# A change to a kernel

A Trainium2 kernel in Tile. Each change is traced through the code before it is run; then its result is given, and at the end why.

## The inputs

From the reference program:

~~~python
D_MODEL = 1024
BATCH = 1
SEQ = 1024
DEPTH = 2
D_INNER = 2 * D_MODEL
D_MLSTM = D_INNER // 2
D_RET = D_INNER - D_MLSTM
N_HEADS_MLSTM = 4
N_HEADS_RET = 4
HD_M = D_MLSTM // N_HEADS_MLSTM
HD_R = D_RET // N_HEADS_RET
CONV_K = 4
CHUNK = 64
EPS = 1e-6
ROPE_BASE = 10000.0
D_IN_PROJ = 5 * D_MLSTM + 2 * N_HEADS_MLSTM + 4 * D_RET
kernel_name = 'hybrid_mlstm_retention_parallel_heads'
_drawn_inputs = setup_inputs
def setup_inputs(seed: int = 0) -> dict:
    key = jax.random.key(seed)
    ks = jax.random.split(key, 16)
    f32 = jnp.float32
    x = jax.random.normal(ks[0], (BATCH, SEQ, D_MODEL), f32)
    c = jax.random.normal(ks[1], (BATCH, D_MODEL), f32)
    offset = jax.random.randint(ks[2], (BATCH, 1), 0, 4096, dtype=jnp.int32)
    positions = offset + jnp.arange(SEQ, dtype=jnp.int32)[None, :]
    w_ada = jax.random.normal(ks[3], (DEPTH, D_MODEL, 3 * D_MODEL), f32) * (0.5 * D_MODEL ** -0.5)
    b_ada = jax.random.normal(ks[4], (DEPTH, 3 * D_MODEL), f32) * 0.02
    norm_g = 1.0 + 0.02 * jax.random.normal(ks[5], (DEPTH, D_MODEL), f32)
    w_in = jax.random.normal(ks[6], (DEPTH, D_MODEL, D_IN_PROJ), f32) * (D_MODEL ** -0.5)
    conv_w = jax.random.normal(ks[7], (DEPTH, CONV_K, 2 * D_MLSTM), f32) * (CONV_K ** -0.5)
    conv_b = jax.random.normal(ks[8], (DEPTH, 2 * D_MLSTM), f32) * 0.02
    b_igate = jax.random.normal(ks[9], (DEPTH, N_HEADS_MLSTM), f32) * 0.1
    b_fgate = (jnp.linspace(3.0, 6.0, N_HEADS_MLSTM, dtype=f32)[None, :]
               + 0.1 * jax.random.normal(ks[10], (DEPTH, N_HEADS_MLSTM), f32))
    gn_m = 1.0 + 0.02 * jax.random.normal(ks[11], (DEPTH, D_MLSTM), f32)
    gn_r = 1.0 + 0.02 * jax.random.normal(ks[12], (DEPTH, D_RET), f32)
    w_out = jax.random.normal(ks[13], (DEPTH, D_INNER, D_MODEL), f32) * (D_INNER ** -0.5)
    final_g = 1.0 + 0.02 * jax.random.normal(ks[14], (D_MODEL,), f32)
    return {'x': x, 'c': c, 'positions': positions, 'w_ada': w_ada, 'b_ada': b_ada,
            'norm_g': norm_g, 'w_in': w_in, 'conv_w': conv_w, 'conv_b': conv_b,
            'b_igate': b_igate, 'b_fgate': b_fgate, 'gn_m': gn_m, 'gn_r': gn_r,
            'w_out': w_out, 'final_g': final_g}
def setup_inputs(seed=0):
    import zlib
    import numpy as np
    out = dict(_drawn_inputs(seed))
    spreads = {}
    factors = {'norm_g': 6.316,
     'conv_b': 64.0,
     'b_igate': 200.0,
     'gn_m': 22.254,
     'gn_r': 8.0,
     'final_g': 24.489}
    for name, (base, spread) in spreads.items():
        noise = np.random.default_rng([zlib.crc32(name.encode()), seed]).standard_normal(out[name].shape)
        drawn = base * np.exp(spread * noise) if base else spread * noise
        out[name] = __import__('jax').numpy.asarray(drawn.astype(out[name].dtype))
    for name, factor in factors.items():
        out[name] = (out[name] * factor).astype(out[name].dtype)
    return out
~~~

## The kernel

This version passes the check below. Parts that the changes do not touch are left out, as marked.

~~~python
import math
from contextlib import ExitStack
import numpy as np
import concourse.bass as bass
import concourse.tile as tile
from concourse import mybir
from concourse.masks import make_identity
from concourse._compat import with_exitstack
F32 = mybir.dt.float32
F32R = mybir.dt.float32r
I32 = mybir.dt.int32
AF = mybir.ActivationFunctionType
ALU = mybir.AluOpType
PSUM = bass.MemoryType.PSUM
DRAM = bass.MemoryType.DRAM
P = 128
D = 1024
T = 1024
DEPTH = 2
HD = 256
NH = 4
KT = D // P
HALF = 512
CH = 256
NCH = T // CH
EPS = 1e-6
OFF_MQ, OFF_MK, OFF_MV, OFF_MO, OFF_MZ, OFF_I = 0, 1024, 2048, 3072, 4096, 5120
OFF_RQ, OFF_RK, OFF_RV, OFF_RZ = 5128, 6152, 7176, 8200
MAG_Q = 1.5 * 2.0 ** 17
MAG_I = 1.5 * 2.0 ** 23
BIG = 1e30
WHOLE = (0, 3)
def place(t):
    return t % 2 if t // 2 in WHOLE else 0
def span(j):
    return CH if j in WHOLE else P
GAMMA = [1.0 - 2.0 ** (-5.0 - h) for h in range(NH)]
C_FREQ = 0
C_GS = 1
C_EPS = 9
N_CONST = 17
def shape_constants():
    c = np.zeros((P, N_CONST), np.float32)
    step = np.arange(128, dtype=np.float32) * (np.float32(1.0) / np.float32(127.0))
    c[:, C_FREQ] = np.float32(1.0) / (10000.0 ** step.astype(np.float64)).astype(np.float32)
    p = np.arange(P, dtype=np.float64)
    for h in range(NH):
        for tt in range(2):
            c[:, C_GS + 2 * h + tt] = GAMMA[h] ** (-(p + 128 * tt))
            c[:, C_EPS + 2 * h + tt] = EPS * 256.0 * GAMMA[h] ** (-2.0 * (p + 128 * tt))
    return c
def two_pi_split():
    c = 1.0 / (2.0 * math.pi)
    def top(v):
        m, e = math.frexp(v)
        return math.ldexp(round(m * 4096.0) / 4096.0, e)
    c1 = top(c)
    c2 = top(c - c1)
    return c1, c2, float(np.float32(c - c1 - c2))
@with_exitstack
def tile_hybrid_trunk(ctx, tc, x, xt, c, positions, w_ada, b_ada, norm_g, w_in, conv_w, conv_b,
                      b_igate, b_fgate, gn_m, gn_r, w_out, final_g, consts, out):
    nc = tc.nc
    V, A, G, PE, Q = nc.vector, nc.scalar, nc.gpsimd, nc.tensor, nc.sync
    x = x[0]
    out = out[0]
    cst = ctx.enter_context(tc.tile_pool(name="cst", bufs=1))
    big = ctx.enter_context(tc.tile_pool(name="big", bufs=62))
    wrk = ctx.enter_context(tc.tile_pool(name="wrk", bufs=2))
    dpool = ctx.enter_context(tc.tile_pool(name="dram", bufs=1, space=DRAM))
    pp = ctx.enter_context(tc.tile_pool(name="pp", bufs=4, space=PSUM))
    pa = ctx.enter_context(tc.tile_pool(name="pa", bufs=4, space=PSUM))
    uid = [0]
    def nm(s):
        uid[0] += 1
        return f"{s}_{uid[0]}"
    def bt(dt=F32, n=512):
        return big.tile([P, n], dt, tag="b", name=nm("b"))
    def wt(tag, n, bufs, dt=F32):
        return wrk.tile([P, n], dt, tag=tag, bufs=bufs, name=nm(tag))
    def ps_a():
        return pa.tile([P, 512], F32, tag="a", name=nm("pa"))
    def ps_p():
        return pp.tile([P, 512], F32, tag="p", name=nm("pp"))
    def f(ap):
        return ap.bitcast(F32)
    clock = [0]
    pending = []
    def launch(gen, delay=0):
        uid[0] += 1
        pending.append([clock[0] + delay, uid[0], gen])
    def tick():
        clock[0] += 1
        while True:
            due = [p for p in pending if p[0] <= clock[0]]
            if not due:
                return
            p = min(due, key=lambda q: (q[0], q[1]))
            try:
                p[0] = clock[0] + next(p[2])
            except StopIteration:
                pending.remove(p)
    def drain():
        while pending:
            tick()
    def run_units(gen):
        for _ in gen:
            tick()
    def mm3(o, lt, rt, start, stop):
        PE.matmul(o, lt[0], rt[0], start=start, stop=False)
        PE.matmul(o, lt[0], rt[1], start=False, stop=False)
        PE.matmul(o, lt[1], rt[0], start=False, stop=stop)
    ident = cst.tile([P, P], F32, tag="ident", name="ident")
    make_identity(nc, ident)
    ones = cst.tile([P, 1], F32, tag="ones", name="ones")
    V.memset(ones, 1.0)
    mhalf = cst.tile([P, 4], F32, tag="mhalf", name="mhalf")
    V.memset(mhalf, -0.5)
    rmask = cst.tile([P, 384], F32, tag="rmask", name="rmask")
    V.memset(rmask, 1.0)
    ones_r = cst.tile([P, P], F32R, tag="ones_r", name="ones_r")
# ... lines 122 to 124 left out
    kc = cst.tile([P, N_CONST], F32, tag="kc", name="kc")
    Q.dma_start(kc, consts)
    xdr = [dpool.tile([D, HALF], F32, name=f"xdr{i}") for i in range(2)]
    ndr = [[[dpool.tile([8, 32, HALF], F32, name=f"ndr{l}_{h}_{i}") for i in range(2)] for h in range(8)]
           for l in range(DEPTH)]
    gdr = [[[[dpool.tile([P, HALF], F32, name=f"gdr{l}_{h}_{m}_{i}") for i in range(2)] for m in range(2)]
            for h in range(8)] for l in range(DEPTH)]
    kdr = [[[dpool.tile([HD, HALF], F32, name=f"kdr{l}_{h}_{i}") for i in range(2)] for h in range(8)]
           for l in range(DEPTH)]
    mdr = [dpool.tile([NH, T], F32, name=f"mdr{l}") for l in range(DEPTH)]
    cols = [None, None]
    gsh = [cst.tile([P, 2, KT], F32, tag=f"gsh{l}", name=f"gsh{l}") for l in range(DEPTH)]
    def load_ada_rows(l):
        rows = wt("rows", P, 2)
        Q.dma_start(rows[0:8, :], norm_g[l].rearrange("(r c) -> r c", c=P))
        Q.dma_start(rows[8:32, :], b_ada[l].rearrange("(r c) -> r c", c=P))
        return rows
    def load_head_rows(l):
        rows = wt("rows", P, 2)
        Q.dma_start(rows[0:16, :], conv_b[l].rearrange("(r c) -> r c", c=P))
        Q.dma_start(rows[16:80, :], conv_w[l].rearrange("t (r c) -> (t r) c", c=P))
        Q.dma_start(rows[80:88, :], gn_m[l].rearrange("(r c) -> r c", c=P))
        Q.dma_start(rows[88:96, :], gn_r[l].rearrange("(r c) -> r c", c=P))
        bg = cst.tile([P, 1], F32, tag=f"bg{l}", name=f"bg{l}")
        Q.dma_start(bg[0:4, :], b_fgate[l].unsqueeze(1))
        Q.dma_start(bg[32:36, :], b_igate[l].unsqueeze(1))
        return rows, bg
    def ada_cols(l, rows):
        cl = cst.tile([P, P], F32, tag=f"cols{l}", name=f"cols{l}")
        bg = None
        pt = ps_a()
        PE.transpose(pt[:, 0:32], rows[0:32, :], ident[0:32, 0:32])
        V.tensor_copy(cl[:, 0:8], pt[:, 0:8])
        V.tensor_copy(cl[:, 104:128], pt[:, 8:32])
        cols[l] = (cl, bg)
    def head_cols(l, rb):
        rows, bg = rb
        cl = cols[l][0]
        pt = ps_a()
        PE.transpose(pt[:, 0:96], rows[0:96, :], ident[0:96, 0:96])
        V.tensor_copy(cl[:, 8:88], pt[:, 0:80])
        V.tensor_scalar(cl[:, 88:96], pt[:, 80:88], 0.25, None, ALU.mult)
        V.tensor_scalar(cl[:, 96:104], pt[:, 88:96], 0.5, None, ALU.mult)
        cols[l] = (cl, bg)
    def gn_col(l, h, ct):
        return cols[l][0][:, 88 + 2 * h + ct:89 + 2 * h + ct]
    cact = cst.tile([P, KT], F32, tag="cact", name="cact")
    cth = cst.tile([P, KT], F32, tag="cth", name="cth")
    def load_cact(crow):
        pt = ps_a()
        PE.transpose(pt[:, 0:8], crow[0:8, :], ident[0:8, 0:8])
        A.activation(cth, pt[:, 0:8], AF.Tanh, scale=0.5)
        V.scalar_tensor_tensor(cact, cth, 1.0, pt[:, 0:8], ALU.add, ALU.mult)
        V.tensor_scalar(cact, cact, 0.5, None, ALU.mult)
    def finish_gsh(l, k, n, psh, psc):
        cl = cols[l][0]
        V.tensor_tensor(gsh[l][:, 1, k:k + n], psh, cl[:, 104 + k:104 + k + n], ALU.add)
        t1 = wt("sm1", 4, 2)[:, 0:n]
        V.scalar_tensor_tensor(t1, psc, 1.0, cl[:, 112 + k:112 + k + n], ALU.add, ALU.add)
        V.tensor_tensor(gsh[l][:, 0, k:k + n], t1, cl[:, k:k + n], ALU.mult)
    def ada_load(l, g):
        raws = []
        for kk in range(KT):
            raw = bt()
            Q.dma_start(raw.rearrange("p (w c) -> p w c", w=2),
                        w_ada[l, kk * P:(kk + 1) * P].rearrange("p (w c) -> p w c", c=D)[:, 0:2, g * 256:(g + 1) * 256])
            raws.append(raw)
        return raws
    def ada_group(raws, acc, kks):
        for kk in kks:
            if kk == 0:
                V.tensor_scalar(acc, raws[0], cact[:, 0:1], None, ALU.mult)
            else:
                V.scalar_tensor_tensor(acc, raws[kk], cact[:, kk:kk + 1], acc, ALU.mult, ALU.add)
    def ada_sums(l, g, acc, pt):
        for which in range(2):
            for i in range(2):
                PE.matmul(pt[:, 4 * g + 2 * which + i:4 * g + 2 * which + i + 1],
                          acc[:, which * 256 + i * P:which * 256 + (i + 1) * P], ones, start=True, stop=True)
# ... lines 204 to 219 left out
        for half in range(2):
# ... lines 221 to 231 left out
    def gate_rows(l, res):
        for half in range(2):
            accs = []
            yield from ada_rows(l, 2 * D + half * 512, accs)
            brow = wt("th", 512, 5)
            Q.dma_start(brow[0:1, :], b_ada[l, 2 * D + half * 512:2 * D + (half + 1) * 512].unsqueeze(0))
            yield 1
            acc = accs[0]
            V.tensor_tensor(acc[0:1, :], acc[0:1, :], brow[0:1, :], ALU.add)
            yield 1
            a2 = (wt("wH", 512, 6, F32R), wt("wL", 512, 6, F32R))
            split_to(a2, acc)
            yield 2
            pt = ps_a()
            for i in range(2):
                PE.matmul(pt, ones_r, a2[i], start=i == 0, stop=i == 1)
            g = bt()
            V.tensor_copy(g, pt)
            res.append(g)
    def gate_cols(l, gcol):
        for half in range(2):
            accs = []
            yield from ada_rows(l, 2 * D + half * 512, accs)
            yield 2
            pt = ps_a()
            for i in range(4):
                PE.matmul(pt[:, i:i + 1], accs[0][:, i * P:(i + 1) * P], ones, start=True, stop=True)
            V.tensor_tensor(gcol[:, 4 * half:4 * half + 4], pt[:, 0:4],
                            cols[l][0][:, 120 + 4 * half:124 + 4 * half], ALU.add)
            yield 1
    def norm_scale(xt, sst, ccs=(0, 1), act_rows=(), rows=range(4)):
        for tt in rows:
            for cc in ccs:
                if tt in act_rows:
                    A.activation(xt[tt][cc], xt[tt][cc], AF.Copy, scale=sst[tt])
                else:
                    V.tensor_scalar(xt[tt][cc], xt[tt][cc], sst[tt], None, ALU.mult)
    def norm_transpose(xt, k):
        pt = ps_a()
        for tt in range(4):
            PE.transpose(pt[:, tt * P:(tt + 1) * P], xt[tt][k // 4][:, (k % 4) * P:(k % 4 + 1) * P], ident)
        return pt
    def norm_evac(l, pt, k, on_act=False):
        hf = wt("acc", 512, 4)
        if on_act:
            A.activation(hf, pt, AF.Identity, scale=gsh[l][:, 0, k:k + 1], bias=gsh[l][:, 1, k:k + 1])
        else:
            V.tensor_scalar(hf, pt, gsh[l][:, 0, k:k + 1], gsh[l][:, 1, k:k + 1], ALU.mult, ALU.add)
        return hf
    def load_w_raw(src, c0, n):
        kk = 512 // n
        raws = []
        for p in range(KT // kk):
            raw = wt("raw", 512, 4)
            Q.dma_start(raw.rearrange("p (a b) -> p a b", a=kk),
                        src[p * kk * P:(p + 1) * kk * P, c0:c0 + n].rearrange("(a p) b -> p a b", p=P))
            raws.append(raw)
            yield raw
    def split_w(raw, n, eng=G):
        wH, wL = wt("wH", 512, 6, F32R), wt("wL", 512, 6, F32R)
        split_to((wH, wL), raw, eng)
        return [(wH[:, a * n:(a + 1) * n], wL[:, a * n:(a + 1) * n]) for a in range(512 // n)]
    def load_w(src, c0, n):
        res = []
        for raw in load_w_raw(src, c0, n):
            res += split_w(raw, n)
        return res
    def half_block(pt, w, hT, half, k0, k1):
        for k in range(k0, k1):
            mm3(pt, w[k], hT[k][half], k == 0, k == KT - 1)
    def proj_units(w, hT, evac):
        for half in range(2):
            pt = ps_p()
            for k0 in (0, 4):
                half_block(pt, w, hT, half, k0, k0 + 4)
                if k0:
                    evac(half, pt)
                yield
    rdr = [[dpool.tile([P, HALF], F32, name=f"rdr{i}{j}") for i in range(2)] for j in range(2)]
    def rotary_tables():
        c1, c2, c3 = two_pi_split()
        tiles = [wt("g", 512, 6) for _ in range(3)]
        ang, turn, tmp, rnd, a1, pos = (t[:, i * CH:(i + 1) * CH] for t in tiles for i in range(2))
        a2 = ang
        for n in range(4):
            i, cs = n // 2, slice((n % 2) * CH, (n % 2 + 1) * CH)
            Q.dma_start(pos.bitcast(I32), positions[0:1, n * CH:(n + 1) * CH].to_broadcast([P, CH]))
            yield 2
            V.tensor_copy(ang, pos.bitcast(I32))
            V.tensor_scalar(ang, ang, kc[:, C_FREQ:C_FREQ + 1], None, ALU.mult)
            V.tensor_copy(a1.bitcast(F32R), ang)
            yield 1
            V.tensor_tensor(a2, ang, a1, ALU.subtract)
            V.tensor_scalar(turn, a1, c3, None, ALU.mult)
            yield 1
            V.scalar_tensor_tensor(turn, a2, c3, turn, ALU.mult, ALU.add)
            V.scalar_tensor_tensor(turn, a2, c2, turn, ALU.mult, ALU.add)
            yield 1
            for src, cc in ((a1, c2), (a2, c1), (a1, c1)):
                V.tensor_scalar(tmp, src, cc, None, ALU.mult)
                V.tensor_scalar(rnd, tmp, MAG_I, -MAG_I, ALU.add, ALU.add)
                yield 1
                V.tensor_tensor(tmp, tmp, rnd, ALU.subtract)
                V.tensor_tensor(turn, turn, tmp, ALU.add)
                yield 1
            parts = ((1, 0.0, tmp), (0, 0.25, a1))
            for which, sh, dst in parts:
                if sh:
                    V.tensor_scalar(turn, turn, sh, None, ALU.add)
                V.tensor_scalar(rnd, turn, MAG_I, -MAG_I, ALU.add, ALU.add)
                V.tensor_tensor(dst, turn, rnd, ALU.subtract)
                yield 1
                V.tensor_scalar(dst, dst, 0.49999994, -0.49999994, ALU.min, ALU.max)
            yield 2
            for which, sh, dst in parts:
                Q.dma_start(rdr[which][i][:, cs], dst)
            yield 2
    def v0_gates(l):
        gr = wt("wgr", KT * 8, 1)
        Q.dma_start(gr.rearrange("p (k g) -> p k g", k=KT),
                    w_in[l, :, OFF_I:OFF_I + 8].rearrange("(k p) g -> p k g", p=P))
        return gr
    def v0_raw(l, k):
        raw = wt("raw", 512, 4)[:, 0:HD]
        Q.dma_start(raw, w_in[l, k * P:(k + 1) * P, OFF_MV:OFF_MV + HD])
        return raw
    def v0_split(gr, raw, k):
        wH, wL = bt(F32R, HD + 8), bt(F32R, HD + 8)
        split_to((wH[:, HD:], wL[:, HD:]), gr[:, k * 8:(k + 1) * 8])
        split_to((wH[:, 0:HD], wL[:, 0:HD]), raw)
        return wH, wL
    def load_v0(l):
        gr = v0_gates(l)
        return [v0_split(gr, v0_raw(l, k), k) for k in range(KT)]
    def v0_units(l, w, hT, vraw, pgs):
        g8 = wt("g8", 8 * 36, 1)
        V.memset(g8, 0.0)
        for t in range(8):
# ... lines 370 to 373 left out
            for k in range(KT):
                hH, hL = hT[k][t // 4]
                mm3(pt[:, 0:HD + 8], (hH[:, ts], hL[:, ts]), w[k], k == 0, k == KT - 1)
            A.copy(vraw[t // 2][:, (t % 2) * HD:(t % 2 + 1) * HD], pt[:, 0:HD])
            V.tensor_copy(g8[:, 36 * t:36 * t + 4], pt[:, HD + 4:HD + 8])
            V.tensor_copy(g8[:, 36 * t + 32:36 * t + 36], pt[:, HD:HD + 4])
            yield
        for half in range(2):
            pg = ps_a()
            for i in range(4):
                t = half * 4 + i
                PE.transpose(pg[0:36, i * P:(i + 1) * P], g8[:, 36 * t:36 * t + 36], ident)
            pgs.append(pg)
    def gate_chain(l, pgs, gt):
        bg = cols[l][1]
        COL = wt("COL", 8 * 16, 1)
# ... lines 390 to 394 left out
        for half in range(2):
# ... lines 396 to 404 left out
        for half in range(2):
# ... lines 406 to 408 left out
        for half in range(2):
# ... lines 410 to 439 left out
        for half in range(2):
            T4 = T4s[half]
            pt = ps_a()
            for i in range(4):
                PE.transpose(pt[:, i * P:(i + 1) * P], T4[:, i * P:(i + 1) * P], ident)
            V.tensor_copy(C4[:, half * 4:(half + 1) * 4],
                          pt.rearrange("p (t k h) -> p t k h", t=4, k=4)[:, :, :, 0:4])
        ME = wt("ME", 32, 1)
# ... lines 448 to 474 left out
    def z_evac(res, m, store=None):
        def evac(half, pz):
            th = wt("th", 512, 5)
            A.activation(th, pz, AF.Tanh, scale=0.5)
            g = wt("g", 512, 6)
            V.scalar_tensor_tensor(g, th, 1.0, pz, ALU.add, ALU.mult)
            res[m][half] = g
            if store is not None:
                Q.dma_start(store[m][half], g)
        return evac
    def o_evac(res, m, store):
        def evac(half, po):
            th = wt("th", 512, 5)
            A.activation(th, po, AF.Tanh, scale=0.5)
            V.scalar_tensor_tensor(res[m][half], th, 1.0, res[m][half], ALU.add, ALU.mult)
            Q.dma_start(store[m][half], res[m][half])
        return evac
    def zcol(hg, m):
        return (OFF_MZ if hg < 4 else OFF_RZ) + (hg % 4) * HD + m * P
    def ocol(hg, m):
        return OFF_MO + hg * HD + m * P
    def gate_path(l, hg, hT, res, m0=0, m1=2, z0=True):
        for m in range(m0, m1):
            if m or z0:
                w = load_w(w_in[l], zcol(hg, m), P)
                yield from proj_units(w, hT, z_evac(res, m, None if hg < 4 else gdr[l][hg]))
            if hg < 4:
                w = load_w(w_in[l], ocol(hg, m), P)
                yield from proj_units(w, hT, o_evac(res, m, gdr[l][hg]))
    def v_path(l, hg, hT, gt, vs):
        h, ml = hg % 4, hg < 4
        w = load_w(w_in[l], (OFF_MV if ml else OFF_RV) + h * HD, HD)
        for half in range(2):
            for jj in range(2):
                j = half * 2 + jj
                pt = ps_p()
                for tt in range(2):
                    o = pt[:, tt * HD:(tt + 1) * HD]
                    ts = slice(jj * CH + tt * P, jj * CH + (tt + 1) * P)
                    for k in range(KT):
                        mm3(o, (hT[k][half][0][:, ts], hT[k][half][1][:, ts]), w[k], k == 0, k == KT - 1)
                    if tt == 0:
                        yield
                vs.append(v_split(hg, gt, pt, j))
                yield
    def v_split(hg, gt, src, j):
        h, ml = hg % 4, hg < 4
        vH, vL = bt(F32R, 516), bt(F32R, 516)
        vH3 = vH.rearrange("p (a b) -> p a b", a=2)
        vL3 = vL.rearrange("p (a b) -> p a b", a=2)
        for tt in range(2):
            o = src[:, tt * HD:(tt + 1) * HD]
            if ml:
                s = gt["eul4"][:, h, 2 * j + tt, 0:1]
            else:
                s = kc[:, C_GS + 2 * h + place(2 * j + tt):C_GS + 2 * h + place(2 * j + tt) + 1]
            A.activation(vH3[:, tt, 0:HD], o, AF.Copy, scale=s)
            V.scalar_tensor_tensor(vL3[:, tt, 0:HD], o, s, f(vH3[:, tt, 0:HD]), ALU.mult, ALU.subtract)
        if ml:
            for dst, src in ((vH3, gt["eH"]), (vL3, gt["eL"])):
                V.tensor_copy(dst[:, :, HD:HD + 2],
                              f(src.rearrange("p (h t o) -> p h t o", h=4, o=2)[:, h, 2 * j:2 * j + 2, :]))
        return vH3, vL3
    def v0_splits(gt, vraw, vs):
        for j in range(NCH):
            vs.append(v_split(0, gt, vraw[j], j))
            yield 1
    def split_to(dst, src, eng=G):
        A.copy(dst[0], src)
        eng.tensor_tensor(dst[1], src, f(dst[0]), ALU.subtract)
    def q_split(src, res, half):
        for jj in range(2):
            q2 = bt(F32R)
            split_to((q2[:, 0:CH], q2[:, CH:2 * CH]), src[:, jj * CH:(jj + 1) * CH])
            res[half * 2 + jj] = q2
    def conv_silu(l, hg, which, m, half, pt, halo):
# ... lines 551 to 565 left out
    def k_store(src, l, hg, m, half):
        zt = wt("th", 512, 5)
        n = HALF - half * CH
        a = n // P
        V.transpose(zt[:, 0:n].rearrange("p (b a c) -> p a b c", a=a, c=32),
                    src[:, 0:n].rearrange("p (a b c) -> p a b c", a=a, c=32))
        Q.dma_start(kdr[l][hg][half][m * P:(m + 1) * P, 0:n], zt[:, 0:n])
    def k_rows(l, hg, j, kt, gt):
        h, ml = hg % 4, hg < 4
        half = j // 2
        a = 2 if half else 4
# ... lines 577 to 584 left out
        kt[j] = (kH.rearrange("p (a b) -> p a b", a=2), kL.rearrange("p (a b) -> p a b", a=2))
        if ml:
            for tt in range(2):
                s = gt["we"][:, h, 2 * j + tt:2 * j + tt + 1]
# ... lines 589 to 597 left out
    def qk_ml(l, hg, which, hT, gt, kt, res):
        for m in range(2):
            w = load_w(w_in[l], (OFF_MK if which else OFF_MQ) + hg * HD + m * P, P)
            halo = wt("halo", 3, 2)
            def evac(half, pt):
                acc = conv_silu(l, hg, which, m, half, pt, halo)
                if not which:
                    q_split(acc, res[m], half)
                    return
                t2 = (bt(F32R), bt(F32R))
                split_to(t2, acc)
                res[m][half] = t2
                k_store(acc, l, hg, m, half)
                if m:
                    for j in ((0, 1), (2,))[half]:
                        launch(k_rows(l, hg, j, kt, gt), 1)
            yield from proj_units(w, hT, evac)
    def qk_ret(l, h, which, hT, kt, res, cosT, sinT):
        base = (OFF_RK if which else OFF_RQ) + h * HD
        su = []
        def evac0(half, p0):
            s, u = wt("acc", 512, 4), wt("acc", 512, 4)
            V.tensor_tensor(s, p0, cosT[half], ALU.mult)
            V.tensor_tensor(u, p0, sinT[half], ALU.mult)
            su.append((s, u))
        def evac1(half, p1):
# ... lines 624 to 629 left out
            for m, src in ((0, s), (1, u)):
# ... lines 631 to 633 left out
                t2 = (bt(F32R), bt(F32R))
                split_to(t2, src)
                res[m][half] = t2
                k_store(src, l, h + 4, m, half)
            if which:
                for j in ((0, 1), (2,))[half]:
                    launch(k_rows(l, h + 4, j, kt, None), 1)
        w = load_w(w_in[l], base, P)
        yield from proj_units(w, hT, evac0)
        w = load_w(w_in[l], base + P, P)
        yield from proj_units(w, hT, evac1)
    def load_rotary(rot):
        for which in range(2):
            for i in range(2):
                t = wt("dm", 512, 2) if which == 0 else wt("nd", 516, 1) if i == 0 else wt("kw", 512, 1)
                Q.dma_start(t[:, 0:HALF], rdr[which][i])
                A.activation(t[:, 0:HALF], t[:, 0:HALF], AF.Sin, scale=2.0 * math.pi)
                rot[which].append(t[:, 0:HALF])
    def attention(l, hg, gt, qT, kT, kt, vs, gp, rot):
        h, ml = hg % 4, hg < 4
        W = HD + 2 if ml else HD
        sds = [None] * NCH
        nrm = [None] * NCH
        st = {"state": None, "cf": None}
        dms = {}
        def dm_load(j):
            if ml and j < NCH:
                dm = dms[j] = wt("dm", 512, 2)[:, 0:384]
                Q.dma_start(dm[:, 0:256], mdr[l][h:h + 1, j * CH:(j + 1) * CH].to_broadcast([P, CH]))
                if j in WHOLE:
                    Q.dma_start(dm[:, 256:384], mdr[l][h:h + 1, j * CH + P:(j + 1) * CH].to_broadcast([P, P]))
        def dm_make(j):
            if ml and j < NCH:
                dm = dms[j]
                for tt, (a, b) in enumerate(((0, 256), (256, 384)) if j in WHOLE else ((0, 128), (128, 256))):
                    G.affine_select(dm[:, a:b], dm[:, a:b], [[1, b - a]], ALU.is_ge, BIG, base=0, channel_multiplier=-1)
                    A.activation(dm[:, a:b], dm[:, a:b], AF.Exp, scale=-1.0, bias=gt["C4"][:, 2 * j + tt, 0, h:h + 1])
        def diagonal(pd, j, tt):
            o = (j % 2) * CH + tt * P
            for dt in range(2):
                kk = kT[dt][j // 2]
                qd = qT[dt][j].rearrange("p (a b) -> p a b", a=2)[:, :, tt * P:(tt + 1) * P]
                for i in range(2):
                    PE.matmul(pd, kk[i][:, o:o + P], qd, start=dt == 0 and i == 0, stop=dt == 1 and i == 1)
        def scores(j):
            half, jo = j // 2, (j % 2) * CH
            dmat = dms.pop(j) if ml else rmask
            ps = ps_a()
            sd = wt("th", 512, 5)
            if j in WHOLE:
                pd = ps[:, CH:2 * CH].rearrange("p (a b) -> p a b", a=2)
                for dt in range(2):
                    kk, qq = kT[dt][half], qT[dt][j]
                    ks = slice(jo, jo + P)
                    mm3(ps[:, 0:CH], (kk[0][:, ks], kk[1][:, ks]), (qq[:, 0:CH], qq[:, CH:2 * CH]), dt == 0, dt == 1)
                diagonal(pd, j, 1)
                V.tensor_tensor(sd[:, 0:CH], ps[:, 0:CH], dmat[:, 0:CH], ALU.mult)
                V.tensor_tensor(sd[:, CH:2 * CH].rearrange("p (a b) -> p a b", a=2), pd,
                                dmat[:, CH:CH + P].unsqueeze(1).to_broadcast([P, 2, P]), ALU.mult)
                V.tensor_tensor(sd[:, CH:CH + P], sd[:, CH:CH + P], sd[:, CH + P:2 * CH], ALU.add)
                n = CH + P
            else:
                p4, s4 = (x.rearrange("p (t a b) -> p t a b", t=2, a=2) for x in (ps, sd))
                for tt in range(2):
                    diagonal(p4[:, tt], j, tt)
                m = dmat[:, 0:CH].rearrange("p (t b) -> p t b", t=2) if ml else dmat[:, CH:CH + P].unsqueeze(1)
                V.tensor_tensor(s4, p4, m.unsqueeze(2).to_broadcast([P, 2, 2, P]), ALU.mult)
                V.tensor_tensor(s4[:, :, 0], s4[:, :, 0], s4[:, :, 1], ALU.add)
                n = CH
            s2 = (wt("sH", 384, 2, F32R)[:, 0:n], wt("sL", 384, 2, F32R)[:, 0:n])
            if j in WHOLE:
                split_to(s2, sd[:, 0:n])
            else:
                split_to([x.rearrange("p (t b) -> p t b", t=2) for x in s2], s4[:, :, 0])
            sds[j] = s2
            dm_load(j + 2)
        def update(tiles):
            j, first = tiles[0] // 2, tiles[0] == 0
            if first:
                st["cf"] = wt("cf", 516, 1).rearrange("p (a b) -> p a b", a=2)
            cf = st["cf"]
            cH, cL = wt("cH", 516, 1, F32R), wt("cL", 516, 1, F32R)
            new = (cH.rearrange("p (a b) -> p a b", a=2), cL.rearrange("p (a b) -> p a b", a=2))
            kk = kt[j]
            for dt in range(2):
                pu = ps_a()
                for t in tiles:
                    tt = t % 2
                    mm3(pu[:, 0:W], (kk[0][:, tt, dt * P:(dt + 1) * P], kk[1][:, tt, dt * P:(dt + 1) * P]),
                        (vs[j][0][:, tt, 0:W], vs[j][1][:, tt, 0:W]), t == tiles[0], t == tiles[-1])
                if first:
                    A.copy(cf[:, dt, 0:W], pu[:, 0:W])
                else:
                    dec = gt["dc"][:, h, tiles[0] - 2:tiles[0] - 1] if ml else float(np.float32(GAMMA[h] ** P))
                    V.scalar_tensor_tensor(cf[:, dt, 0:W], cf[:, dt, 0:W], dec, pu[:, 0:W], ALU.mult, ALU.add)
            split_to((new[0][:, :, 0:W], new[1][:, :, 0:W]), cf[:, :, 0:W], V)
            st["state"] = new
        def values(j, tts):
            state = st["state"]
            sH, sL = sds[j]
            if tts[0] == 0:
                st["nd"] = wt("nd", 516, 1).rearrange("p (a b) -> p a b", a=2) if ml else None
                nrm[j] = wt("n", 512, 1).rearrange("p (a b) -> p a b", a=2)
            nd3 = st["nd"]
            src = {}
            for tt in tts:
                pi = None
                if j > 0:
                    pi = ps_a()
                    for dt in range(2):
                        qq = qT[dt][j]
                        mm3(pi[:, 0:W], (qq[:, tt * P:(tt + 1) * P], qq[:, CH + tt * P:CH + (tt + 1) * P]),
                            (state[0][:, dt, 0:W], state[1][:, dt, 0:W]), dt == 0, ml and dt == 1)
                    if ml:
                        A.activation(nd3[:, tt, 0:W], pi[:, 0:W], AF.Copy,
                                     scale=gt["wi"][:, h, 2 * j + tt - 2:2 * j + tt - 1])
                acc = not ml and j > 0
                po = pi if acc else ps_a()
                sources = [(tt, tt * P)]
                if j in WHOLE:
                    sources = [(si, 256 if si else tt * P) for si in range(tt + 1)]
                for n, (si, so) in enumerate(sources):
                    mm3(po[:, 0:W], (sH[:, so:so + P], sL[:, so:so + P]),
                        (vs[j][0][:, si, 0:W], vs[j][1][:, si, 0:W]), n == 0 and not acc, n == len(sources) - 1)
                if ml:
                    if j > 0:
                        V.tensor_tensor(nd3[:, tt, 0:W], po[:, 0:W], nd3[:, tt, 0:W], ALU.add)
                    else:
                        A.copy(nd3[:, tt, 0:W], po[:, 0:W])
                else:
                    src[tt] = po[:, 0:HD]
            if not ml:
                normalise(j, tts, src)
            elif tts[-1] == 1:
                normalise(j, (0, 1), [nd3[:, tt, 0:HD] for tt in range(2)])
        def normalise(j, tts, src):
# ... lines 770 to 776 left out
            rs = wt("rsd", 2, 2)[:, 0:n]
            if ml:
                den = st["nd"][:, :, HD]
                q = wt("qd", 2, 2)
# ... lines 781 to 796 left out
        def finish(j):
# ... lines 798 to 804 left out
            for tb in range(4):
                last = Q.dma_start(ndr[l][hg][half][:, :, tb * P:(tb + 1) * P].rearrange("b j t -> j b t"),
                                   st["z"][tb * 32:(tb + 1) * 32, :].rearrange("p (b t) -> p b t", b=8))
            if hg == 3 and j == NCH - 1:
                with tc.issue_after(last.ins):
                    load_rotary(rot)
        if ml:
            dm_load(0)
            dm_load(1)
# ... lines 814 to 839 left out
    class OutLoads:
        def __init__(self, l):
            self.l, self.yT, self.ready = l, [None] * 16, []
            self.todo = [(half, cc, k) for half in range(2) for cc in range(2) for k in range(16)]
        def stage(self, n=1):
            for half, cc, k in self.todo[:n]:
                raw = wt("raw", 512, 4)
                Q.dma_start(raw, w_out[self.l, k * P:(k + 1) * P, cc * 512:(cc + 1) * 512])
                wH, wL = wt("wH", 512, 6, F32R), wt("wL", 512, 6, F32R)
                split_to((wH, wL), raw, G if cc else V)
                if cc == 0:
                    hg, ct = k // 2, k % 2
                    yr, gr = wt("acc", 512, 4), wt("g", 512, 6)
                    Q.dma_start(yr, ndr[self.l][hg][half].rearrange("b j t -> (b j) t")[ct * P:(ct + 1) * P])
                    Q.dma_start(gr, gdr[self.l][hg][ct][half])
                    g4 = gr.rearrange("p (a b c) -> p a b c", a=4, c=32)
                    V.tensor_tensor(g4, yr.rearrange("p (b a c) -> p a b c", a=4, c=32), g4, ALU.mult)
                    y2 = (bt(F32R), bt(F32R))
                    gn = gn_col(self.l, hg, ct)
                    A.activation(y2[0], gr, AF.Copy, scale=gn)
                    V.scalar_tensor_tensor(y2[1], gr, gn, f(y2[0]), ALU.mult, ALU.subtract)
                    self.yT[k] = y2
                self.ready.append((self.yT[k], (wH, wL)))
            del self.todo[:n]
        def take(self):
            self.stage()
            return self.ready.pop(0)
    def out_units(l, half, cc, loads, evac, alone=0):
        banks = [ps_a() if cc else ps_p() for _ in range(4)]
        def product(k, piece, i):
            y, w = piece
            if l == 0:
                cs = slice(i * P, (i + 1) * P)
                mm3(banks[i], (w[0][:, cs], w[1][:, cs]), y, k == 0, k == 15)
            else:
                ts = slice(i * P, (i + 1) * P)
                mm3(banks[i], (y[0][:, ts], y[1][:, ts]), w, k == 0, k == 15)
        together = 16 - alone
        for k in range(together):
            piece = loads.take()
            for i in range(4):
                product(k, piece, i)
            yield
        pieces = [loads.take() for _ in range(alone)]
        for i in range(4):
            for k in range(together, 16):
                product(k, pieces[k - together], i)
            evac(half, cc, i, banks[i])
            if alone:
                yield
    def column_evac(gcol, xn, sq, keep):
        def evac(half, cc, i, bank):
            ct = cc * 4 + i
            xr = bt()
            Q.dma_start(xr, xt[ct * P:(ct + 1) * P, half * HALF:(half + 1) * HALF])
            V.scalar_tensor_tensor(xr, bank, gcol[:, ct:ct + 1], xr, ALU.mult, ALU.add)
            if ct == 0:
                A.activation(sq, xr, AF.Square)
            else:
                o = wt("th", 512, 5)
                A.activation(o, xr, AF.Square)
                (V if half and cc else G).tensor_tensor(sq, sq, o, ALU.add)
            xn[ct] = xr
            if cc == 0:
                keep(ct)
        return evac
    def keep_rows(half, xn):
        def keep(ct):
            z = wt("th", 512, 5)
            V.transpose(z.rearrange("p (b c) -> p b c", c=32), xn[ct].rearrange("p (b c) -> p b c", c=32))
            Q.dma_start(xdr[half][ct * P:(ct + 1) * P, :], z)
        return keep
    def row_evac(gb, xnew, ss, done=None):
        def evac(half, cc, tt, bank):
            xr = bt()
            src = xdr[half].rearrange("(g i) (b j) -> b i g j", i=32, j=32)[:, :, cc * 16:(cc + 1) * 16, :]
            for b in range(4):
                Q.dma_start(xr[b * 32:(b + 1) * 32, :].rearrange("i (g j) -> i g j", j=32), src[4 * tt + b])
            tmp = wt("th", 512, 5)
            V.tensor_tensor(tmp, bank, gb[cc], ALU.mult)
            V.tensor_tensor(xr, xr, tmp, ALU.add)
            A.activation(tmp, xr, AF.Square, accum_out=ss[:, tt, cc:cc + 1])
            xnew[tt][cc] = xr
            if done:
                done((tt,))
        return evac
    def new_ss():
        return cst.tile([P, 8], F32, tag="ss", bufs=2, name=nm("ss")).rearrange("p (a b) -> p a b", a=4)
    def row_rstd(ss, tag, rows=(0, 1, 2, 3)):
        n = len(rows)
        s = cst.tile([P, 4], F32, tag=tag, bufs=2, name=nm("s"))[:, 0:n]
        V.tensor_tensor(s, ss[:, rows[0]:rows[-1] + 1, 0], ss[:, rows[0]:rows[-1] + 1, 1], ALU.add)
        rs = cst.tile([P, 4], F32, tag=tag + "r", bufs=2, name=nm("rs"))
        V.tensor_scalar(s, s, 1.0 / D, EPS, ALU.mult, ALU.add)
        G.tensor_tensor(rs[:, 0:n], s, mhalf[:, 0:n], ALU.pow)
        return [rs[:, tt:tt + 1] for tt in range(n)]
    def norm_later(l, xn, sq, hT, half, keep, gaps):
        yield gaps[0]
        pt = ps_a()
        for i in range(4):
            PE.matmul(pt[:, i:i + 1], sq[:, i * P:(i + 1) * P], ones, start=True, stop=True)
        s = cst.tile([P, 4], F32, tag="nrm", bufs=2, name=nm("s"))
        rs = cst.tile([P, 4], F32, tag="nrmr", bufs=2, name=nm("rs"))
        V.tensor_scalar(s, pt[:, 0:4], 1.0 / D, EPS, ALU.mult, ALU.add)
        G.tensor_tensor(rs, s, mhalf, ALU.pow)
        dg = wt("g", 512, 6)
        V.tensor_tensor(dg.rearrange("p (a b) -> p a b", a=4), ident.unsqueeze(1).to_broadcast([P, 4, P]),
                        rs.unsqueeze(2).to_broadcast([P, 4, P]), ALU.mult)
        for ct in range(4, KT):
            keep(ct)
        yield gaps[1]
        pr = ps_a()
        PE.matmul(pr, f(ones_r), dg, start=True, stop=True)
        R = wt("g", 512, 6)
        A.copy(R, pr)
        for k in range(KT):
            gain, shift = gsh[l][:, 0, k:k + 1], gsh[l][:, 1, k:k + 1]
            hT[k][half] = (bt(F32R), bt(F32R))
            V.tensor_tensor(xn[k], xn[k], R, ALU.mult)
            A.activation(hT[k][half][0], xn[k], AF.Identity, scale=gain, bias=shift)
            A.activation(xn[k], xn[k], AF.Identity, scale=gain, bias=shift)
            G.tensor_tensor(hT[k][half][1], xn[k], f(hT[k][half][0]), ALU.subtract)
            yield gaps[2]
    def final_scale(xn, rs, tt, half, fg):
        row = half * 4 + tt
        for cc in range(2):
            if cc:
                V.scalar_tensor_tensor(xn[tt][cc], xn[tt][cc], rs, fg[1], ALU.mult, ALU.mult)
            else:
                A.activation(xn[tt][cc], xn[tt][cc], AF.Copy, scale=rs)
            Q.dma_start(out[row * P:(row + 1) * P, cc * 512:(cc + 1) * 512], xn[tt][cc])
    def final_rows(xn, ss, half, fg, rows):
        for tt in rows:
            s, rs = (cst.tile([P, 4], F32, tag=t, bufs=2, name=nm(t))[:, 0:1] for t in ("nrm", "nrmr"))
            V.tensor_scalar(s, ss[:, tt, 0:1], ss[:, tt, 1:2], EPS * D, ALU.add, ALU.add)
            G.tensor_tensor(rs, s, mhalf[:, 0:1], ALU.pow)
            final_scale(xn, rs, tt, half, fg)
    def final_later(xn, ss, half, fg):
        for tt in range(4):
            yield 2
            final_rows(xn, ss, half, fg, (tt,))
    def gains_later(xn, fg):
        for tt in range(4):
            yield 2
            V.tensor_tensor(xn[tt][0], xn[tt][0], fg[0], ALU.mult)
    manual = ctx.enter_context(tc.manual_schedule(engines={mybir.EngineType.PE}))
    startup = tc.manual_schedule()
    startup.__enter__()
    hT = [[None, None] for _ in range(KT)]
    def load_x(half):
        xt = [[bt() for _ in range(2)] for _ in range(4)]
        for tt in range(4):
            row = half * 4 + tt
            for cc in range(2):
                Q.dma_start(xt[tt][cc], x[row * P:(row + 1) * P, cc * 512:(cc + 1) * 512])
        return xt
    def squares(xt, ss, rows):
        for tt in rows:
            for cc in range(2):
                o = wt("th", 512, 5)
                if cc:
                    V.scalar_tensor_tensor(o, xt[tt][cc], 1.0, xt[tt][cc], ALU.mult, ALU.mult,
                                           accum_out=ss[:, tt, cc:cc + 1])
                else:
                    A.activation(o, xt[tt][cc], AF.Square, accum_out=ss[:, tt, cc:cc + 1])
    def w_raw(col, p):
        raw = bt()
        Q.dma_start(raw.rearrange("p (a b) -> p a b", a=4),
                    w_in[0, p * 512:(p + 1) * 512, col:col + P].rearrange("(a p) b -> p a b", p=P))
        return raw
# ... lines 1010 to 1031 left out
    for l in range(DEPTH):
# ... lines 1033 to 1042 left out
        def first(half, k):
            hH, hL = hT[k][half]
            for i, w in enumerate(wf):
                if k == 0:
                    pf[i][half] = ps_p() if i < 2 else ps_a()
                PE.matmul(pf[i][half], w[k][0], hH, start=k == 0, stop=False)
                PE.matmul(pf[i][half], w[k][1], hH, start=False, stop=False)
            for i, w in enumerate(wf):
                PE.matmul(pf[i][half], w[k][0], hL, start=False, stop=k == KT - 1)
        if l == 0:
            seq = [(half, k) for g in range(4) for half in range(2) for k in (2 * g, 2 * g + 1)]
# ... lines 1054 to 1059 left out
            for step in script.split():
# ... lines 1061 to 1080 left out
                elif what == "D":
                    warm = ps_a()
                    for i in range(n):
                        PE.matmul(warm[:, 0:256], rmask[:, 0:P], rmask[:, 0:256], start=True, stop=True)
                elif what == "P":
                    ada_sums(0, n, accs[n], pad)
# ... lines 1087 to 1121 left out
        for half in range(2):
# ... lines 1123 to 1126 left out
        run_units(v0_units(l, load_v0(l) if l else w0, hT, vraw, pgs))
        launch(gate_chain(l, pgs, gt), 1)
        if l == 0:
            ada_cols(1, load_ada_rows(1))
# ... lines 1131 to 1136 left out
        for hg in range(8):
            ml = hg < 4
            if hg == 0:
                rot = [[], []]
# ... lines 1141 to 1145 left out
            kT = [[None, None], [None, None]]
            qT = [[None] * NCH, [None] * NCH]
            if hg == 4:
                run_units(v_path(l, hg, hT, gt, vs))
            for which, res in ((0, qT), (1, kT)):
                if ml:
                    run_units(qk_ml(l, hg, which, hT, gt, kt, res))
                else:
                    run_units(qk_ret(l, hg % 4, which, hT, kt, res, *rot))
            if 0 < hg < 4:
                launch(attention(l, hg, gt, qT, kT, kt, vs, gp, rot), 4 if hg == 3 else 7)
            if hg not in (0, 4):
                run_units(v_path(l, hg, hT, gt, vs))
            if hg == 0:
                launch(v0_splits(gt, vraw, vs), 1)
            if hg == 0 or hg > 3:
                launch(attention(l, hg, gt, qT, kT, kt, vs, gp, rot), 2 if hg == 0 else 0)
            if hg == 7:
                loads = OutLoads(l)
                for _ in gate_path(l, hg, hT, gp, 1):
                    loads.stage()
                    tick()
            if hg == 1 and l == 0:
                launch(rotary_tables(), 0)
            if hg == 5:
                launch(gate_cols(l, gcol) if l == 0 else gate_rows(l, gb))
            if hg == 3 and l + 1 < DEPTH:
                launch(ada_columns_later(l + 1))
        nhT = [[None, None] for _ in range(KT)]
        if l == DEPTH - 1:
            fg = []
            for cc in range(2):
                t = bt()
                Q.dma_start(t, final_g[cc * 512:(cc + 1) * 512].unsqueeze(0).to_broadcast([P, 512]))
                V.tensor_scalar(t, t, math.sqrt(D), None, ALU.mult)
                fg.append(t)
        for half in range(2):
            if l < DEPTH - 1:
                xn, sq = [None] * KT, bt()
                keep = keep_rows(half, xn)
                evac = column_evac(gcol, xn, sq, keep)
                run_units(out_units(l, half, 0, loads, evac))
                run_units(out_units(l, half, 1, loads, evac, 2 if half else 0))
                launch(norm_later(l + 1, xn, sq, nhT, half, keep, (1, 2, 1) if half else (3, 3, 1)))
                continue
            xn = [[None, None] for _ in range(4)]
            ss = new_ss()
            run_units(out_units(l, half, 0, loads, row_evac(gb, xn, ss)))
            launch(gains_later(xn, fg))
            if half == 0:
                run_units(out_units(l, half, 1, loads, row_evac(gb, xn, ss)))
                launch(final_later(xn, ss, half, fg))
            else:
                last = row_evac(gb, xn, ss, lambda rows: final_rows(xn, ss, 1, fg, rows))
                run_units(out_units(l, half, 1, loads, last, 4))
        hT = nhT
_INS = ['x', 'xt', 'c', 'positions', 'w_ada', 'b_ada', 'norm_g', 'w_in', 'conv_w', 'conv_b', 'b_igate', 'b_fgate',
        'gn_m', 'gn_r', 'w_out', 'final_g']
_OUTS = [((1, T, D), 'float32')]
def kernel(**inputs):
    import numpy as _np
    import concourse.bacc as _bacc
    from concourse.bass_utils import run_bass_kernel_spmd as _run
    nc = _bacc.Bacc("TRN2", target_bir_lowering=False, num_devices=1, dynamic_dma_scratch_size=1024)
    arrays, args = {}, []
    for name in _INS:
        a = _np.ascontiguousarray(inputs['x'][0].T if name == 'xt' else inputs[name])
        arrays[f"in_{name}_dram"] = a
        args.append(nc.dram_tensor(f"in_{name}_dram", a.shape, mybir.dt.from_np(a.dtype), kind="ExternalInput").ap())
    a = shape_constants()
    arrays["in_consts_dram"] = a
    args.append(nc.dram_tensor("in_consts_dram", a.shape, mybir.dt.from_np(a.dtype), kind="ExternalInput").ap())
    for i, (shape, dtype) in enumerate(_OUTS):
        dt = mybir.dt.from_np(_np.dtype(dtype))
        args.append(nc.dram_tensor(f"out_{i}_dram", shape, dt, kind="ExternalOutput").ap())
    with tile.TileContext(nc) as tc:
# ... lines 1222 to 1226 left out
~~~

## The check

Each version is built for the chip and then run in the instruction-level simulator with its race detector on. The run must end, and the outputs must be finite and agree with the reference within bounds. A version can fail by a data race, a semaphore race, a deadlock, NaN or inf, wrong values, a read of memory that it has not written, or a refusal by the build. The simulator fills memory that was never written with NaN and refuses most reads of bytes that still belong to an earlier tile. Tile gives a tile its slot at its first write; tiles of one tag take their slots in the order in which the code first writes them, while other ready work may be reordered; a deadlock over slots is found when the kernel is built.

## Change 1, to the kernel above

~~~diff
--- before.py
+++ after.py
@@ -702,7 +702,7 @@
                 n = CH
             s2 = (wt("sH", 384, 2, F32R)[:, 0:n], wt("sL", 384, 2, F32R)[:, 0:n])
             if j in WHOLE:
-                split_to(s2, sd[:, 0:n])
+                split_to(s2, sd[:, 0:n], V if hg + j == 0 else G)
             else:
                 split_to([x.rearrange("p (t b) -> p t b", t=2) for x in s2], s4[:, :, 0])
             sds[j] = s2
@@ -740,10 +740,13 @@
                 pi = None
                 if j > 0:
                     pi = ps_a()
-                    for dt in range(2):
-                        qq = qT[dt][j]
-                        mm3(pi[:, 0:W], (qq[:, tt * P:(tt + 1) * P], qq[:, CH + tt * P:CH + (tt + 1) * P]),
-                            (state[0][:, dt, 0:W], state[1][:, dt, 0:W]), dt == 0, ml and dt == 1)
+                    for part in range(2):
+                        for dt in range(2):
+                            qq = qT[dt][j]
+                            for i in range(2 - part):
+                                PE.matmul(pi[:, 0:W], qq[:, i * CH + tt * P:i * CH + (tt + 1) * P],
+                                          state[part][:, dt, 0:W], start=part + dt + i == 0,
+                                          stop=ml and part + dt == 2)
                     if ml:
                         A.activation(nd3[:, tt, 0:W], pi[:, 0:W], AF.Copy,
                                      scale=gt["wi"][:, h, 2 * j + tt - 2:2 * j + tt - 1])
@@ -1166,7 +1169,7 @@
                     loads.stage()
                     tick()
             if hg == 1 and l == 0:
-                launch(rotary_tables(), 0)
+                launch(rotary_tables(), 14)
             if hg == 5:
                 launch(gate_cols(l, gcol) if l == 0 else gate_rows(l, gb))
             if hg == 3 and l + 1 < DEPTH:
@@ -1186,7 +1189,7 @@
                 evac = column_evac(gcol, xn, sq, keep)
                 run_units(out_units(l, half, 0, loads, evac))
                 run_units(out_units(l, half, 1, loads, evac, 2 if half else 0))
-                launch(norm_later(l + 1, xn, sq, nhT, half, keep, (1, 2, 1) if half else (3, 3, 1)))
+                launch(norm_later(l + 1, xn, sq, nhT, half, keep, (1, 2, 1) if half else (14, 2, 1)))
                 continue
             xn = [[None, None] for _ in range(4)]
             ss = new_ss()
~~~

### Trace

1. The hunks, in order.
 - `scores`: for `j in WHOLE`, `split_to(s2, sd[:, 0:n], V if hg + j == 0 else G)`. This touches the engine that writes the low half in tag "sL".
 - `values`: the three products of `mm3` become loops over `part`, `dt` and `i`. This touches the bank `pi` (pool `pa`, tag "a"), `qT`, `state`, and the start and stop flags.
 - `launch(rotary_tables(), 14)`: the delay goes from 0 to 14. This touches three "g" tiles and the DRAM tiles `rdr`.
 - `norm_later` for half 0: gaps go from (3, 3, 1) to (14, 2, 1). This touches the ticks at which its two `ps_a()` banks are written, two "g" tiles, and the writes of `nhT`.

2. Hunk 1. The condition `hg + j == 0` holds only for hg = 0, j = 0, in both layers. There `split_to` runs `A.copy(dst[0], src)` and then `V.tensor_tensor(dst[1], src, f(dst[0]), ALU.subtract)`. All three operands are in SBUF, start at partition 0 and are 384 wide. VectorE may read and write SBUF, and an F32R output on V already occurs in `update`, which calls `split_to(..., V)`. The data dependence on `A.copy` and on the preceding V writes of `sd` is tracked by tile. The value is the same subtraction. This closes.

3. Hunk 2. For part = 0: dt = 0 gives i = 0, 1, and dt = 1 gives i = 0, 1. For part = 1: `range(1)`, so i = 0 for dt = 0 and for dt = 1. That is six matmuls: q0·s0, q1·s0 (dt 0), the same for dt 1, then q0·s1 for dt 0 and dt 1. The old code had q0·s0, q0·s1, q1·s0 per dt, so the set of products is the same.

 Flags: `part + dt + i == 0` holds only for the first, so there is one start. `part + dt == 2` holds only for part = 1, dt = 1, which is the last. Without `ml` no stop is set, and `po = pi` goes on with `n == 0 and not acc` false. Slices: i = 1, tt = 1 gives 384:512, the same as `CH + tt * P:CH + (tt + 1) * P`. The bank's group stays whole, since the start is the first matmul. The Trainium skill's PSUM page says that `first_mm` clears the bits, over the bank and the written quadrants, and of these six matmuls only the first has it, so the later five add. This closes.

4. Hunk 3. Ticks used by `rotary_tables` per n: 2 + 1 + 1 + 1, then 3 × 2, then 1 + 1 + 2 + 2, which is 17, so 68 for four n. With 14 added, the last `Q.dma_start(rdr...)` comes about 80 ticks after the launch at the end of hg = 1. The reader is `load_rotary(rot)` in `finish` for hg == 3, j == 3.

 Could it be written in the code before the last `rdr` write? hg = 2 and hg = 3 have 16 units each of q and k and 8 units of `v_path`. The gate path calls and the attention loop's yields are in lines left out (1141 to 1145, 814 to 839). The order of those two events cannot be settled from the printed lines, so the question stays open.

 "g" tiles: rotary holds 3 of 6. `z_evac` takes one per half, and the o evacuation reads it within the same m and stores it. No cycle appears in the printed lines.

5. Hunk 4, the clock. `launch` sets the due time to the present clock, call it c. It is called after half 0's second `run_units` has ended. Half 1 then runs `out_units(l, 1, 0, ...)` with `alone` 0: `together` is 16, so there are 16 yields, and `run_units` ticks once after each. Ticks 1 to 16 fall in cc = 0; the four evacuations follow tick 16 without a yield.

 - Tick 1: clock c + 1; the generator reaches `yield gaps[0]` = 14, so its due time is c + 15.
 - Tick 15: `pt = ps_a()`, four matmuls with `ones`, then V and G work, `keep(4..7)`, and `yield gaps[1]` = 2, so the due time is c + 17.
 - Tick 16: nothing from it.
 - Tick 17: it resumes with `pr = ps_a()` and `PE.matmul(pr, f(ones_r), dg, ...)`.

 With the old gaps (3, 3, 1) the times were c + 4 and c + 7, both inside cc = 0, where the output banks are `ps_p()`.

6. What does the code write before tick 17? After tick 16 the cc = 0 generator ends and `out_units(l, 1, 1, loads, evac, 2)` begins. Its first line is `banks = [ps_a() if cc else ps_p() for _ in range(4)]`, now four tiles of tag "a". Before its first yield it runs k = 0: `product(k, piece, i)` for i = 0..3, so all four banks get their first write. Only then does tick 17 run. Tag "a" has `bufs=4` in `pa`.

 So the first writes of tag "a" are in this order: `pt` (tick 15), banks 0, 1, 2, 3, then `pr`. `pt` is freed by `V.tensor_scalar(s, pt[:, 0:4], ...)`, which depends only on earlier work, so banks 0 to 3 get their slots. `pr` is then a fifth live tile on four slots.

7. Can `pr` be given a slot later without harm? A bank is released only after `evac(half, cc, i, banks[i])`. With `alone` = 2 that comes after the products k = 14 and 15 of that bank, while k = 1..15 all come in the code after tick 17. Bank 0 therefore needs PE matmuls written after the matmul into `pr`. PE is under `tc.manual_schedule(engines={mybir.EngineType.PE})`, entered for the whole kernel, so its instructions keep the code's order and the later products cannot pass the `pr` matmul.

 The cycle: the `pr` matmul waits for the release of bank 0; that release waits for `V.scalar_tensor_tensor(xr, bank, ...)`; that waits for the products k = 1..15 on bank 0; those stand behind the `pr` matmul on PE.

8. Could another pending generator shift the tick count? `tick` adds exactly one to the clock whatever is pending, and the due time is set from this generator's own yields. Could `stop` or `loads.take` add a yield? `OutLoads.take` is no generator. For half 0, cc = 1 has `alone` 0, and the launch follows its end, so c is the clock after its last tick. The path is fixed: l = 0, half = 0 is met once in every build, since `DEPTH - 1` = 1.

 For half 1 the gaps (1, 2, 1) are unchanged.

9. Weighing. Hunks 1 and 2 close. Hunk 3 leaves a possible read of `rdr` ahead of its write, undecided on the printed lines. Hunk 4 gives a slot cycle on tag "a" that does not depend on timing, and slot deadlocks are found at the build, ahead of anything the simulator could meet. The forecast is that the build stops on a deadlock between `pr` and the four output banks of half 1, cc = 1.

Verdict before the run: it deadlocks (chance of passing: 4 in 100).

### Result

The version deadlocked.

~~~text
DeadlockException: Deadlock detected!
Tile pa_2432_12152 (needed by I-12153, InstMatmult from kernel.py::955) is waiting for a slot of tag 'a' of pool 'pa' (bufs=4); all of that tag's slots are held by pa_2425_12130, pa_2426_12131, pa_2427_12132, pa_2428_12133.
Tile wH_2447_12212 (needed by I-12214, InstTensorCopy from kernel.py::543) is waiting for a slot of tag 'wH' of pool 'wrk' (bufs=6); all of that tag's slots are held by wH_2398_12021, wH_2401_12039, wH_2412_12080, wH_2430_12136, wH_2437_12164, wH_2442_12188.
Tile raw_2466_12306 (needed by I-12307, InstDMACopy from kernel.py::850) is waiting for a slot of tag 'raw' of pool 'wrk' (bufs=4); all of that tag's slots are held by raw_2446_12210, raw_2451_12234, raw_2456_12258, raw_2461_12282.
If the tiles on a line above must be live at the same time, raise bufs= for their tag or give some of them another tag.
  line 1224, in kernel: with tile.TileContext(nc) as tc:
~~~

## Trying a fix

Steps 5 to 7 found this fault: pa_2432_12152 is `pr`, and its holders pa_2425 to pa_2428 are the four banks of half 1, cc = 1. The gap 14 set it off; with 13, `pr` falls on tick 16, before those banks.

~~~diff
--- before.py
+++ after.py
@@ -1190,5 +1190,5 @@
                 run_units(out_units(l, half, 0, loads, evac))
                 run_units(out_units(l, half, 1, loads, evac, 2 if half else 0))
-                launch(norm_later(l + 1, xn, sq, nhT, half, keep, (1, 2, 1) if half else (14, 2, 1)))
+                launch(norm_later(l + 1, xn, sq, nhT, half, keep, (1, 2, 1) if half else (13, 2, 1)))
                 continue
             xn = [[None, None] for _ in range(4)]
~~~

`pt` now falls on tick 14 and `pr` with `A.copy(R, pr)` on tick 16, both before cc = 1 takes its banks, so every "a" slot is released by earlier work. In "big", 32 tiles of `yT`, 16 of `nhT`, one `sq` and eight of `xn` make 57 of 62. The open risk is the order of `rdr` writes and `load_rotary`, which the printed yields make likely safe. Chance of passing: 88 in 100.

The patched version passed the check.

The run confirms that gap 13 removes the cycle and shows no second fault; the patched version was not run on a chip. The patch cures the fault for the check and gives up one tick of the intended delay, with `gaps[1]` kept at 2. `pr` sits on the last tick before cc = 1, so no spare tick is left. The forecast's "likely safe" order for `rdr` guesses at left-out lines, and no run tested hunk 3 alone.

## Why change 1 failed

The deciding rule is the build's: a tile gets its slot at its first write, and tiles of one tag in code order. That the later products may not pass the matmul that waits comes from the kernel's own manual PE order.

Before the change, both tag "a" tiles of half 0's `norm_later` were written and read inside cc = 0 of half 1, where the output banks come from `pp`. The "wH" and "raw" waits are likely loads backed up behind the cycle.

On a chip. The build stops while the instructions are being ordered, so no program exists and nothing reaches a chip.

The trace in hindsight. The forecast was right, and by the real cause. Steps 5 to 7 decided it, and their tick and bank counts hold when recounted.

One count in step 4 is loose: `proj_units` yields 4 times, so `qk_ml` has 8 units for q and 8 for k in each hg. Its 16 holds only for q and k together, and would be false read as 16 for each. The forecast does not rest on it.

Step 4's doubt about `rdr` rested on left-out lines. The patched version keeps `launch(rotary_tables(), 14)` and hunks 1 and 2, and it passed, so the check found no fault in them together. The trace did not foresee the "wH" and "raw" waits listed beside the cycle.

To carry over. When the delay of a launched generator changes, count ticks to the first write of each of its tiles and check which loop is then holding that tag. If that loop holds all `bufs` slots, and releasing any of them needs instructions that stand in the code behind the waiting first write on the same engine, and that engine is kept in code order, the build deadlocks.
